# A change to a kernel

A Trainium2 kernel in Tile. Each change is traced through the code before it is run; then its result is given, and at the end why.

## The inputs

From the reference program:

~~~python
D_MODEL = 1024
BATCH = 1
SEQ = 1024
DEPTH = 2
N_MIXERS = 2
Q_BLOCK = 128
EPS = 1e-6
POS_OFFSET_MAX = 4096
MLA_HEADS = 16
MLA_NOPE = 64
MLA_ROPE = 32
MLA_V = 64
MLA_Q_RANK = 384
MLA_KV_RANK = 256
ROPE_BASE = 10000.0
MLA_GATE = MLA_HEADS * MLA_V
MLA_IN = MLA_Q_RANK + MLA_KV_RANK + MLA_ROPE + MLA_GATE
DIFF_HD = 64
DIFF_HEADS = D_MODEL // (2 * DIFF_HD)
DIFF_W = DIFF_HEADS * 2 * DIFF_HD
DIFF_IN = 4 * DIFF_W
N_MLA = (DEPTH + 1) // 2
N_DIFF = DEPTH // 2
kernel_name = "hybrid_mla_diffattn_adaln_encoder"
_drawn_inputs = setup_inputs
def setup_inputs(seed: int = 0) -> dict:
    key = jax.random.key(seed)
    ks = jax.random.split(key, 24)
    f32 = jnp.float32
    D = D_MODEL
    def nrm(k, shape, fan_in):
        return jax.random.normal(k, shape, f32) * (fan_in ** -0.5)
    def gain(k, shape):
        return 1.0 + 0.02 * jax.random.normal(k, shape, f32)
    x = jax.random.normal(ks[0], (BATCH, SEQ, D), f32)
    c = jax.random.normal(ks[1], (BATCH, D), f32)
    offs = jax.random.randint(ks[2], (BATCH, 1), 0, POS_OFFSET_MAX, dtype=jnp.int32)
    positions = (offs + jnp.arange(SEQ, dtype=jnp.int32)[None, :]).astype(jnp.int32)
    return {
        "x": x,
        "c": c,
        "positions": positions,
        "ada_w": nrm(ks[3], (DEPTH, D, 3 * D), D),
        "ada_b": 0.02 * jax.random.normal(ks[4], (DEPTH, 3 * D), f32),
        "norm_g": gain(ks[5], (DEPTH, D)),
        "mla_w_in": nrm(ks[6], (N_MLA, D, MLA_IN), D),
        "mla_q_norm_g": gain(ks[7], (N_MLA, MLA_Q_RANK)),
        "mla_w_q_up": nrm(ks[8], (N_MLA, MLA_Q_RANK, MLA_HEADS * (MLA_NOPE + MLA_ROPE)), MLA_Q_RANK),
        "mla_kv_norm_g": gain(ks[9], (N_MLA, MLA_KV_RANK)),
        "mla_w_kv_up": nrm(ks[10], (N_MLA, MLA_KV_RANK, MLA_HEADS * (MLA_NOPE + MLA_V)), MLA_KV_RANK),
        "mla_w_o": nrm(ks[11], (N_MLA, MLA_GATE, D), MLA_GATE),
        "diff_w_in": nrm(ks[12], (N_DIFF, D, DIFF_IN), D),
        "diff_lq1": 0.1 * jax.random.normal(ks[13], (N_DIFF, DIFF_HD), f32),
        "diff_lk1": 0.1 * jax.random.normal(ks[14], (N_DIFF, DIFF_HD), f32),
        "diff_lq2": 0.1 * jax.random.normal(ks[15], (N_DIFF, DIFF_HD), f32),
        "diff_lk2": 0.1 * jax.random.normal(ks[16], (N_DIFF, DIFF_HD), f32),
        "diff_head_g": gain(ks[17], (N_DIFF, 2 * DIFF_HD)),
        "diff_w_o": nrm(ks[18], (N_DIFF, DIFF_W, D), DIFF_W),
        "final_g": gain(ks[19], (D,)),
    }
def setup_inputs(seed=0):
    import zlib
    import numpy as np
    out = dict(_drawn_inputs(seed))
    spreads = {}
    factors = {'ada_b': 2.768,
     'norm_g': 5.533,
     'mla_q_norm_g': 8.0,
     'mla_kv_norm_g': 8.0,
     'diff_lq1': 3.784,
     'diff_lk1': 5.814,
     'diff_lq2': 3.726,
     'diff_lk2': 5.218,
     'diff_head_g': 8.0,
     'final_g': 2.822}
    for name, (base, spread) in spreads.items():
        noise = np.random.default_rng([zlib.crc32(name.encode()), seed]).standard_normal(out[name].shape)
        drawn = base * np.exp(spread * noise) if base else spread * noise
        out[name] = __import__('jax').numpy.asarray(drawn.astype(out[name].dtype))
    for name, factor in factors.items():
        out[name] = (out[name] * factor).astype(out[name].dtype)
    return out
~~~

## The kernel

This version passes the check below. Parts that the changes do not touch are left out, as marked.

~~~python
import math
from contextlib import ExitStack
import concourse.bass as bass
import concourse.tile as tile
from concourse import mybir
from concourse.masks import make_identity
F32 = mybir.dt.float32
F32R = mybir.dt.float32r
I32 = mybir.dt.int32
AF = mybir.ActivationFunctionType
ALU = mybir.AluOpType
AX = mybir.AxisListType
PSUM = bass.MemoryType.PSUM
DRAM = bass.MemoryType.DRAM
P = 128
D = 1024
# ... lines 17 to 19 left out
QR, KVR, ROPE = 384, 256, 32
LAT = QR + KVR + ROPE
H0, NOPE, HV = 16, 64, 64
QK0 = NOPE + ROPE
# ... lines 24 to 38 left out
    for _ in range(7):
# ... lines 40 to 45 left out
def body(tc, x, c, positions, ada_w, ada_b, norm_g, mla_w_in, mla_q_norm_g, mla_w_q_up,
         mla_kv_norm_g, mla_w_kv_up, mla_w_o, diff_w_in, diff_lq1, diff_lk1, diff_lq2,
         diff_lk2, diff_head_g, diff_w_o, final_g, out, dbg=None):
    nc = tc.nc
    ctx = ExitStack()
    with ctx:
# ... lines 52 to 54 left out
        psp = ctx.enter_context(tc.tile_pool(name="ps", bufs=2, space=PSUM))
# ... lines 56 to 61 left out
        def page(shape=(P, D), dt=F32, name="pg"):
            return pgp.tile(list(shape), dt, tag="pg", name=nm(name))
        def S_():
            return psp.tile([P, 2, 512], F32, tag="S", name=nm("S"))
# ... lines 66 to 68 left out
            return psp.tile([P, 512], F32, tag="A", name=nm("A"))
        def cl(n, tag, bufs=2, dt=F32):
            return col.tile([P, n], dt, tag=tag, bufs=bufs, name=nm(tag))
        def cst(shape, name, dt=F32):
            return const.tile(list(shape), dt, name=name)
        V, A, G, T = nc.vector, nc.scalar, nc.gpsimd, nc.tensor
# ... lines 75 to 82 left out
        def lo(eng, o, i, h):
            (V if eng == "V" else G).tensor_tensor(o, i, f(h), op=ALU.subtract)
        def rsqrt_steps(v, y, t):
# ... lines 86 to 89 left out
            for _ in range(3):
# ... lines 91 to 94 left out
                V.scalar_tensor_tensor(y, t, 1.5, y, op0=ALU.add, op1=ALU.mult)
                yield 1
        def rsqrt(v, n):
            y, t = cl(n, f"rsy{n}"), cl(n, f"rst{n}")
            for _ in rsqrt_steps(v, y, t):
# ... lines 100 to 107 left out
        class Rows:
            def __init__(self, name):
                self.name = name
                self.t = {}
            def alloc(self, hf, js=range(4)):
                for j in js:
                    for z in range(2):
                        self.t[z, hf, j] = page((P, 2, 512), F32R, self.name)
            def half(self, z, k, hf):
                return self.t[z, hf, k // 2][:, k % 2, :]
            def tile(self, z, k, st):
                return self.half(z, k, st // 4)[:, (st % 4) * P:(st % 4 + 1) * P]
# ... lines 120 to 125 stand in the diff
        pi = page((P, 3, P), I32, "scratch")
        prow, pint = pi[0:8, 0], pi[0:8, 1:3]
        cT, colsT, posT = cst([P, 8], "cT"), cst([P, 72], "colsT"), cst([P, 24], "posT")
        gq, gkv = colsT[:, 64:67], colsT[:, 67:69]
# ... lines 130 to 139 left out
        def small_columns():
            A.activation(ce, crow, AF.Tanh, scale=0.5)
            V.tensor_scalar(ce, ce, 0.5, 0.5, op0=ALU.mult, op1=ALU.add)
            V.tensor_tensor(ce, ce, crow, op=ALU.mult)
            tp = T_()
            T.transpose(tp[:, 0:8], ce, ident[0:8, 0:8])
            V.tensor_copy(cT, tp[:, 0:8])
            tp = T_()
            T.transpose(tp[:, 0:69], rows[0:69, :], ident[0:69, 0:69])
            V.tensor_copy(colsT[:, 0:69], tp[:, 0:69])
            V.tensor_scalar(pint[:, 0, :], prow, 16, None, op0=ALU.arith_shift_right)
            V.tensor_scalar(pint[:, 1, :], prow, 65535, None, op0=ALU.bitwise_and)
            V.tensor_copy(pfl[:, 0, :], prow)
            V.tensor_copy(pfl[:, 1:3, :], pint)
            tp = T_()
            for j in range(3):
                T.transpose(tp[:, j * 8:j * 8 + 8], pfl[:, j, :], ident[0:8, 0:8])
            V.tensor_copy(posT, tp[:, 0:24])
# ... lines 158 to 164 stand in the diff
                (V if e == "V" else G).tensor_scalar(src[j], src[j], r[:, j:j + 1], 1.0, op0=ALU.mult, op1=ALU.mult)
        def transpose4(xn, kt):
            tp = T_()
            for j in range(4):
# ... lines 169 to 182 stand in the diff
                tp = T_()
                for i in range(4):
                    T.transpose(tp[:, i * P:(i + 1) * P], acc[:, (4 * j + i) * P:(4 * j + i + 1) * P], ident)
                V.tensor_reduce(red[:, part, 4 * j:4 * j + 4], tp.rearrange("p (a b) -> p a b", b=P),
                                axis=AX.X, op=ALU.add)
        def ada_cols(layer, res):
            red = cst([P, 2, 8], f"ada{layer}")
            for part in range(2):
                for acc in ada_acc(layer, part):
                    yield
                ada_red(acc, red, part)
            b, a = red[:, 0, :], red[:, 1, :]
            V.tensor_tensor(red.rearrange("p a b -> p (a b)"), red.rearrange("p a b -> p (a b)"), ab[layer], op=ALU.add)
            V.scalar_tensor_tensor(a, a, 1.0, ng[layer], op0=ALU.add, op1=ALU.mult)
            res += [a, b]
            yield
        def ada_gate(layer, res):
            for acc in ada_acc(layer, 2):
                yield
            g = page(name="gate")
            nc.sync.dma_start(g[0:1, :], ada_b[layer:layer + 1, 2 * D:3 * D])
            V.tensor_tensor(acc[0:1, :], acc[0:1, :], g[0:1, :], op=ALU.add)
            for j in range(2):
                tp = A_()
                T.matmul(tp, ones, acc[:, j * 512:(j + 1) * 512], start=True, stop=True)
# ... lines 208 to 220 stand in the diff
            return (lambda k, s: tiles[k // kn][0][:, k % kn, s]), (lambda k, s: tiles[k // kn][1][:, k % kn, s])
        def silu_of(ps, o, n):
            e = page(name="sig")[:, 0:n]
# ... lines 224 to 232 stand in the diff
            return h_, l_
        def o_split(oT, og, hf, k):
            src = og[k][:, hf * 512:(hf + 1) * 512]
            hi("A", oT.half(0, k, hf), src)
            lo("V", oT.half(1, k, hf), src, oT.half(0, k, hf))
        def out_mm(ps, st, oT, wo, ks):
            for n in range(2):
                cn = slice(n * 512, (n + 1) * 512)
                for k in ks:
                    T.matmul(ps[:, n], oT.tile(0, k, st), wo[k][0][:, cn], start=k == 0, stop=False)
                    T.matmul(ps[:, n], oT.tile(0, k, st), wo[k][1][:, cn], start=False, stop=False)
                    T.matmul(ps[:, n], oT.tile(1, k, st), wo[k][0][:, cn], start=False, stop=k == 7)
        def project_out(st, oT, wo, gate, res, o, ps=None):
            if ps is None:
                ps = S_()
                out_mm(ps, st, oT, wo, range(8))
            V.tensor_tensor(o, ps.rearrange("p a b -> p (a b)"), gate, op=ALU.mult)
            G.tensor_tensor(o, o, res, op=ALU.add)
        def pump(g, n=1):
            for _ in range(n):
                if next(g, 0) == 0:
                    return
        NL = LAT // 2
        xt = []
        for st in range(8):
            t = page(name="x")
            nc.sync.dma_start(t, x[0, st * P:(st + 1) * P, :])
# ... lines 260 to 273 stand in the diff
            u = (k * 2 + n) * 2 + z
            if u // 3 == len(wlp):
                wlp.append(page((P, 3, NL), F32R, "wlp"))
            return wlp[u // 3][:, u % 3, :]
        ab0 = cst([P, 2, 8], "ab0")
        hT = Rows("hT")
        acc3 = [S_(), S_(), (A_(), A_())]
        half = lambda ps, n: (ps[n][:, 0:NL] if isinstance(ps, tuple) else ps[:, n, 0:NL])
        def lat_mm(ps, st, ks):
            for n in range(2):
                for k in ks:
                    o = half(ps, n)
# ... lines 286 to 311 stand in the diff
            tp = T_()
            for i in range(4):
                T.transpose(tp[:, i * P:(i + 1) * P], acc[:, i // 2, (i % 2) * P:(i % 2 + 1) * P], ident)
            cs = slice(2 * c, 2 * c + 2)
            V.tensor_reduce(ab0[:, :, cs], tp.rearrange("p (q a b) -> p q a b", q=2, b=P), axis=AX.X, op=ALU.add)
            V.tensor_tensor(ab0[:, :, cs], ab0[:, :, cs], ab[0].rearrange("p (a b) -> p a b", b=8)[:, :, cs], op=ALU.add)
            V.scalar_tensor_tensor(ab0[:, 1, cs], ab0[:, 1, cs], 1.0, ng[0][:, cs], op0=ALU.add, op1=ALU.mult)
            for hf in range(2):
                hT.alloc(hf, (c,))
                for kt in (2 * c, 2 * c + 1):
                    sl = slice(hf * 512, (hf + 1) * 512)
# ... lines 323 to 335 stand in the diff
        ang, inv = tr[:, 0], tr[:, 4, 0]
        for i, v in enumerate(INV_FREQ):
            G.memset(inv[:, i:i + 1], v)
        V.tensor_tensor(ang, posT[:, 0:8].unsqueeze(2).to_broadcast([P, 8, 16]),
                        inv.unsqueeze(1).to_broadcast([P, 8, 16]), op=ALU.mult)
        trig = []
        for i, off in enumerate((0.25, 0.0)):
            kk, r = tr[:, 3], tr[:, 1 + i]
            V.tensor_scalar(kk, ang, 0.5 / math.pi, off, op0=ALU.mult, op1=ALU.add)
            V.tensor_scalar(kk, kk, ROUND, None, op0=ALU.add)
            V.tensor_scalar(kk, kk, ROUND, None, op0=ALU.subtract)
            src = ang
            for p in two_pi_parts():
                V.scalar_tensor_tensor(r, kk, -p, src, op0=ALU.mult, op1=ALU.add)
                src = r
            if off:
                V.tensor_scalar(r, r, 0.5 * math.pi, None, op0=ALU.add)
            V.tensor_scalar(r, r, 3.1415925, -3.1415925, op0=ALU.min, op1=ALU.max)
# ... lines 354 to 363 stand in the diff
                ps = acc3[st]
            else:
                ps = S_()
                lat_mm(ps, st, range(8))
            t = page((P, LAT), name="lat")
            if isinstance(ps, tuple):
                for n in range(2):
# ... lines 371 to 380 stand in the diff
            G.tensor_tensor(tmp[:, 0:16], x1, cc, op=ALU.mult)
            G.tensor_tensor(tmp[:, 16:32], x2, sn, op=ALU.mult)
            G.tensor_tensor(tmp[:, 32:48], x1, sn, op=ALU.mult)
            G.tensor_tensor(tmp[:, 48:64], x2, cc, op=ALU.mult)
            G.tensor_tensor(krs[:, j, 0:16], tmp[:, 0:16], tmp[:, 16:32], op=ALU.subtract)
            G.tensor_tensor(krs[:, j, 16:32], tmp[:, 32:48], tmp[:, 48:64], op=ALU.add)
        def lat_norm(hf):
            lat, sq, sk, krs = lats[hf]
            ms = cl(8, "msl")
            V.tensor_scalar(ms[:, 0:4], sq, 1.0 / QR, EPS, op0=ALU.mult, op1=ALU.add)
            V.tensor_scalar(ms[:, 4:8], sk, 1.0 / KVR, EPS, op0=ALU.mult, op1=ALU.add)
            r = rsqrt(ms, 8)
            for j in range(4):
                G.tensor_scalar(lat[j][:, 0:QR], lat[j][:, 0:QR], r[:, j:j + 1], 1.0, op0=ALU.mult, op1=ALU.mult)
                G.tensor_scalar(lat[j][:, QR:QR + KVR], lat[j][:, QR:QR + KVR], r[:, 4 + j:5 + j], 1.0, op0=ALU.mult, op1=ALU.mult)
# ... lines 396 to 407 stand in the diff
        def gate_tile(w):
            wh, wlo = w
            o = page(name="og")
            al = slice(0, P)
            ps = S_()
            for hf in range(2):
                mm3(ps[:, hf], range(8), lambda k: wh(k, al), lambda k: wlo(k, al),
                    lambda k: hT.half(0, k, hf), lambda k: hT.half(1, k, hf))
            silu_of(ps.rearrange("p a b -> p (a b)"), o, D)
            og.append(o)
        def trig_T():
            res = []
            for src in (cosA, sinA):
                dst, rep = page(name="trigT"), page((P, 8, 8, 16), name="rep")
                for st in range(8):
                    V.tensor_scalar(rep[:, st], src[:, st].unsqueeze(1).to_broadcast([P, 8, 16]), SC0, None, op0=ALU.mult)
                for hf in range(2):
# ... lines 425 to 427 left out
                    A.activation(dst[:, hf * 512:(hf + 1) * 512], tp, AF.Copy)
                res.append(dst)
            return res
        RD = drp.tile([2, H0, ROPE, D], F32R, name="RD")
        def rope_weights(g):
            rwh, rwl = page((P, 3, 2, 8, 16), F32R, "rwh"), page((P, 3, 2, 8, 16), F32R, "rwl")
            for pr in range(4):
                h0 = g * 8 + 2 * pr
                raw = page((P, 3, 2, QK0), name="qraw")
                nc.sync.dma_start(raw.rearrange("p a b c -> p a (b c)"),
                                  mla_w_q_up[0, :, h0 * QK0:(h0 + 2) * QK0].rearrange("(j p) n -> p j n", p=P))
                for X in range(2):
                    s_ = raw[:, :, :, NOPE + X * 16:NOPE + X * 16 + 16]
                    d_ = slice(2 * pr, 2 * pr + 2)
                    hi("P", rwh[:, :, X, d_, :], s_)
                    lo("P", rwl[:, :, X, d_, :], s_, rwh[:, :, X, d_, :])
            w_ = lambda t, k, X: t[:, k, X].rearrange("p a b -> p (a b)")
            return (lambda k, X: w_(rwh, k, X)), (lambda k, X: w_(rwl, k, X))
        def rope_half(g, w, hf):
            sl = slice(hf * 512, (hf + 1) * 512)
            px = []
            for X in range(2):
                ps = A_()
                mm3(ps, range(3), lambda k: w[0](k, X), lambda k: w[1](k, X),
                    lambda k: latH[k][:, sl], lambda k: latL[k][:, sl])
                px.append(ps)
            m, m2 = page((P, 2, 512), name="rm"), page((P, 2, 512), name="rm")
            rh, rl = page((P, 2, 512), F32R, "rh"), page((P, 2, 512), F32R, "rl")
            V.tensor_tensor(m[:, 0], px[0], cosT[:, sl], op=ALU.mult)
            V.tensor_tensor(m[:, 1], px[0], sinT[:, sl], op=ALU.mult)
            V.tensor_tensor(m2[:, 0], px[1], sinT[:, sl], op=ALU.mult)
            V.tensor_tensor(m2[:, 1], px[1], cosT[:, sl], op=ALU.mult)
            G.tensor_tensor(m[:, 0], m[:, 0], m2[:, 0], op=ALU.subtract)
            G.tensor_tensor(m[:, 1], m[:, 1], m2[:, 1], op=ALU.add)
            hi("A", rh, m)
            lo("P", rl, m, rh)
# ... lines 464 to 488 stand in the diff
            elif m in (1, 4):
                rw = rope_weights(m // 4)
            elif m in (2, 3, 5, 6):
                g, hf = divmod(m - 2 - (m > 4), 2)
                rope_half(g, rw, hf)
            if m == 4:
                pump(ada, 99)
# ... lines 496 to 511 stand in the diff
                for i in range(4):
                    Vt[4 * qd + i] = page((P, 8, P), F32R, "V2")
            ps = A_()
            for j in range(2):
                st = 2 * s2 + j
                sl = slice(st * P, (st + 1) * P)
                mm3(ps[:, j * 256:(j + 1) * 256], range(2), lambda k: latH[3 + k][:, sl],
                    lambda k: latL[3 + k][:, sl], lambda k: w[:, 0, k], lambda k: w[:, 1, k])
            pv = ps.rearrange("p (a b c) -> p a b c", a=2, b=4)
            for i in range(4):
                t = Vt[4 * qd + i]
                h_, l_ = t[:, 2 * s2:2 * s2 + 2, 0:64], t[:, 2 * s2:2 * s2 + 2, 64:128]
# ... lines 524 to 530 stand in the diff
                              mla_w_q_up[0, :, h0 * QK0:(h0 + 2) * QK0].rearrange("(j p) n -> p j n", p=P))
# ... lines 532 to 541 stand in the diff
        def q_half(pr, qw, hf):
            ps = A_()
            mm3(ps, range(3), lambda k: qw(0, k), lambda k: qw(1, k),
                lambda k: latH[k][:, hf * 512:(hf + 1) * 512], lambda k: latL[k][:, hf * 512:(hf + 1) * 512])
            for i in range(2):
                h = 2 * pr + i
                q = Qt[h, hf] = page((QK0, 2, 512), F32R, "Q")
                for z in range(2):
                    nc.sync.dma_start(f(q[NOPE:QK0, z]), f(RD[z, h, :, hf * 512:(hf + 1) * 512]))
                src = ps[i * 64:(i + 1) * 64, :]
                A.activation(q[0:64, 0], src, AF.Copy, scale=SC0)
                V.scalar_tensor_tensor(q[0:64, 1], src, SC0, f(q[0:64, 0]), op0=ALU.mult, op1=ALU.subtract)
        def k_half(pr, kw, hf):
            sl = slice(hf * 512, (hf + 1) * 512)
            ps = A_()
            mm3(ps, range(2), lambda k: kw(0, k), lambda k: kw(1, k), lambda k: latH[3 + k][:, sl], lambda k: latL[3 + k][:, sl])
            for i in range(2):
                b = (2 * pr + i) % 3
                src = ps[i * 64:(i + 1) * 64, :]
                hi("A", Kh[b][0:64, sl], src)
                V.tensor_tensor(Kl[b][0:64, sl], src, f(Kh[b][0:64, sl]), op=ALU.subtract)
        def transpose_unit(p, pth, ptl, j, n):
            tp = T_()
            for i in range(4):
                kt = 4 * n + i
                T.transpose(tp[:, i * P:(i + 1) * P], p[:, kt * P:(kt + 1) * P], ident)
            return tp
        def split_unit(tp, pth, ptl, j, n):
            src = tp.rearrange("p (a b) -> p a b", b=P)
# ... lines 571 to 573 left out
        class Unit0:
            def __init__(self, u):
                self.h, self.qt = divmod(u, 8)
            def scores(self):
                q = Qt[self.h, self.qt // 4]
                b = self.h % 3
                sl = slice((self.qt % 4) * P, (self.qt % 4 + 1) * P)
                self.ps = S_()
                for n in range(2):
                    kn = slice(n * 512, (n + 1) * 512)
# ... lines 584 to 595 left out
        class Chunk:
# ... lines 597 to 600 left out
            def split(self, unit, tps, between=lambda: None):
                for n in range(2):
                    if n:
                        between()
                    if unit.qt % 2 == 0:
                        self.h[n], self.l[n] = page((P, 4, 256), F32R, "pth"), page((P, 4, 256), F32R, "ptl")
                    split_unit(tps[n], self.h, self.l, unit.qt % 2, n)
        def pv0(h, ch):
            v = Vt[h]
            ps = A_()[:, 0:256]
            for kt in range(8):
                T.matmul(ps, v[:, kt, :], ch.h[kt // 4][:, kt % 4, :], start=kt == 0, stop=False)
                T.matmul(ps, v[:, kt, :], ch.l[kt // 4][:, kt % 4, :], start=False, stop=kt == 7)
            return ps
        def out0(h, qc, ps):
            r = slice((h % 2) * 64, (h % 2) * 64 + 64)
            ro = slice(64 - (h % 2) * 64, 128 - (h % 2) * 64)
            sl = slice(qc * 256, (qc + 1) * 256)
            t = cl(256, "ot")
            A.activation(t[r, :], ps[ro, :], AF.Copy)
            V.tensor_tensor(t[r, :], ps[r, :], t[r, :], op=ALU.add)
            G.tensor_tensor(og[h // 2][r, sl], t[r, :], og[h // 2][r, sl], op=ALU.mult)
        fill = {}
        def at(step, fn):
            fill.setdefault(step, []).append(fn)
# ... lines 626 to 634 stand in the diff
                else:
# ... lines 636 to 646 stand in the diff
            nc.sync.dma_start(f(Kh[i][NOPE:QK0, :]), f(Kh[0][NOPE:QK0, :]))
            nc.sync.dma_start(f(Kl[i][NOPE:QK0, :]), f(Kl[0][NOPE:QK0, :]))
        for hf in range(2):
            k_half(0, kw, hf)
        for hf in range(2):
            q_half(0, qw, hf)
        for i in range(4):
            v_rows(0, i)
        NU = 8 * H0
# ... lines 656 to 667 stand in the diff
        with tc.manual_schedule(engines=MAN):
            for u in range(-2, NU + 2):
                if u + 2 < NU:
                    units[u + 2].scores()
                if 0 <= u + 1 < NU:
# ... lines 673 to 677 left out
                if 0 <= u < NU:
                    tps = chunks[u // 2].transposes(units[u])
                if u + 2 < NU:
                    units[u + 2].maximum()
                if 0 <= u < NU:
# ... lines 683 to 687 left out
        X1 = drp.tile([D, D], F32, name="X1")
        VD = drp.tile([2, D, D], F32R, name="VD")
        GD = drp.tile([D, D], F32, name="GD")
        QD = drp.tile([H1, 2, P, D], F32R, name="QD")
        KD = drp.tile([H1, 2, P, D], F32R, name="KD")
        hT = Rows("hT")
# ... lines 694 to 710 left out
        def v_unit(cq, s2, w):
# ... lines 712 to 716 left out
            src = ps.rearrange("p (a b) -> p a b", b=256)
# ... lines 718 to 746 left out
        def load1(h):
# ... lines 748 to 760 left out
            for z in range(2):
                t = page((P, 8, P), F32R, "Vd")
                nc.sync.dma_start(f(t), f(VD[z, :, h * P:(h + 1) * P]).rearrange("(j p) n -> p j n", p=P))
                v.append(t)
# ... lines 765 to 768 left out
        o_split(oT, og, 0, 7)
        res = res_tile(x[0], 0)
        x1 = []
        oT.alloc(1)
        for st in range(4):
            rn = res_tile(x[0], st + 1)
            x1.append(out_rows0(st, res))
            res = rn
            for k in (2 * st, 2 * st + 1):
                o_split(oT, og, 1, k)
        xn = x1
        norm_rows(xn, "P")
        x1 = []
        for st in range(4, 8):
            rn = res_tile(x[0], st + 1) if st < 7 else None
            x1.append(out_rows0(st, res))
            res = rn
# ... lines 786 to 805 stand in the diff
            elif i < 12:
                pr, is_q = divmod(i - 4, 2)
                for h in (2 * pr, 2 * pr + 1):
                    qk_unit(QD if is_q else KD, h, w, is_q)
                pump(gg, 2)
# ... lines 811 to 813 left out
            if i == 10:
                hg = page((P, P), name="hg")
                nc.sync.dma_start(hg, diff_head_g[0:1, :].to_broadcast([P, P]))
                G.tensor_scalar(hg, hg, 1.0 - LINIT, 1.0, op0=ALU.mult, op1=ALU.mult)
            if i == 1:
# ... lines 819 to 822 left out
                lsum = cst([1, 2], "lsum")
# ... lines 824 to 826 left out
                V.tensor_reduce(lsum, ltmp, axis=AX.X, op=ALU.add)
                A.activation(lsum, lsum, AF.Exp)
                nlam1 = cst([1, 1], "nlam1")
# ... lines 830 to 844 left out
            if 2 <= i < 10:
                qt = i - 2
# ... lines 847 to 854 left out
        class Unit1:
# ... lines 856 to 859 left out
            def scores(self, c_):
                qq, k1, k2 = heads[self.h][0:3]
                sl = slice(self.qt * P, (self.qt + 1) * P)
                ps = self.ps[c_] = S_()
                for n in range(2):
                    kn = slice(n * 512, (n + 1) * 512)
                    T.matmul(ps[:, n], qq[c_][:, sl], k1[c_][:, kn], start=True, stop=False)
                    T.matmul(ps[:, n], qq[c_][:, sl], k2[c_][:, kn], start=False, stop=True)
            def maximum(self, c_):
# ... lines 869 to 871 left out
                V.tensor_tensor_reduce(out=p, in0=pf, in1=dist[self.qt], op0=ALU.subtract, op1=ALU.max,
                                       scale=1.0, scalar=-3.0e38, accum_out=m)
# ... lines 874 to 877 left out
            def exp(self, c_):
# ... lines 879 to 881 left out
                A.activation(p, p, AF.Exp, bias=self.m[c_],
                             scale=2.0 ** -(self.h + 1),
                             accum_out=L0[self.h][:, self.qt:self.qt + 1] if c_ == 0 else self.l1)
            def ratio(self):
                l1 = self.l1
                V.reciprocal(l1, l1)
                nxt = units[self.u + 1] if self.u + 1 < NU else None
                if nxt:
                    nxt.neg(0)
                V.scalar_tensor_tensor(l1, L0[self.h][:, self.qt:self.qt + 1], nlam, l1, op0=ALU.mult, op1=ALU.mult)
            def combine(self):
                p0, p1 = self.p
                G.tensor_scalar(p1, p1, self.l1, 1.0, op0=ALU.mult, op1=ALU.mult)
                G.tensor_tensor(p0, p0, p1, op=ALU.add)
                self.p = p0
        def pv1(acc, h, ch, n):
            v = heads[h][3]
            ps = acc[:, 0:256]
# ... lines 900 to 904 left out
        def out1(h, qc, t):
            tp = A_()
            for j in range(2):
                T.transpose(tp[:, j * P:(j + 1) * P], t[:, j * P:(j + 1) * P], ident)
# ... lines 909 to 916 stand in the diff
            V.tensor_tensor(ms, l0, l0, op=ALU.mult)
            yield 1
            V.tensor_scalar(ss, ss, 1.0 / P, None, op0=ALU.mult)
            yield 1
            V.scalar_tensor_tensor(ms, ms, EPS, ss, op0=ALU.mult, op1=ALU.add)
            yield 1
            yield from rsqrt_steps(ms, y, t)
            for qt in range(8):
                V.scalar_tensor_tensor(o[:, qt], o[:, qt], y[:, qt:qt + 1], g[:, qt], op0=ALU.mult, op1=ALU.mult)
                if qt % 2:
                    yield 1
        def finish1b(h):
            o = O1[h]
            ot = page(name="ogT")
            for n in range(2):
                tp = A_()
                for i in range(4):
                    T.transpose(tp[:, i * P:(i + 1) * P], o[:, 4 * n + i], ident)
# ... lines 935 to 941 stand in the diff
        with tc.manual_schedule(engines=MAN):
            fin = iter(())
            for u in range(-3, NU + 4):
                if 0 <= u + 2 < NU:
                    units[u + 2].maximum(0)
                if 0 <= u + 1 < NU:
# ... lines 948 to 950 left out
                if 0 <= u + 2 < NU:
                    units[u + 2].maximum(1)
                    units[u + 2].exp(0)
                pump(fin)
                if u % 8 == 4 and u // 8 + 1 < H1:
                    heads[u // 8 + 1] = load1(u // 8 + 1)
                if 2 <= u < NU + 2:
                    ch = u // 2 - 1
                    if u % 2 == 0:
                        acc = A_()
                    pv1(acc, ch // 4, chunks[ch], u % 2)
                if 0 <= u < NU:
                    tps = chunks[u // 2].transposes(units[u])
                if 0 <= u + 3 < NU:
                    if (u + 3) % 8 == 0:
                        h = (u + 3) // 8
                        O1[h], SS[h], L0[h] = page((P, 8, P), name="o"), cl(8, "oss", 3), cl(8, "l0", 3)
                    units[u + 3].scores(0)
                    units[u + 3].scores(1)
                if 0 <= u + 1 < NU:
                    units[u + 1].combine()
                pump(fin)
                if 0 <= u < NU:
                    chunks[u // 2].split(units[u], tps, lambda: pump(fin))
                if 0 <= u + 2 < NU:
                    units[u + 2].exp(1)
                if 4 <= u < NU + 4 and u % 2 == 0:
                    ch = u // 2 - 2
                    out1(ch // 4, ch % 4, t)
                if 2 <= u < NU + 2 and u % 2 == 1:
                    t = cl(256, "ot")
                    A.activation(t, acc[:, 0:256], AF.Copy)
                if u >= 10 and u % 8 == 2:
                    fin = finish1(u // 8 - 1)
# ... lines 985 to 992 stand in the diff
        fg = page(name="fg")
        nc.sync.dma_start(fg, final_g.unsqueeze(0).to_broadcast([P, D]))
        part = [S_(), S_()]
        for st in range(2):
            out_mm(part[st], st, oT, wo, range(7))
        for _ in fin:
            pass
        finish1b(7)
        o_split(oT, og, 0, 7)
        for st in range(2):
            out_mm(part[st], st, oT, wo, (7,))
        oT.alloc(1)
        for k in range(8):
            o_split(oT, og, 1, k)
# ... lines 1007 to 1017 stand in the diff
            nc.sync.dma_start(out[0, st * P:(st + 1) * P, :], o)
INS=['x','c','positions','ada_w','ada_b','norm_g','mla_w_in','mla_q_norm_g','mla_w_q_up','mla_kv_norm_g','mla_w_kv_up','mla_w_o','diff_w_in','diff_lq1','diff_lk1','diff_lq2','diff_lk2','diff_head_g','diff_w_o','final_g']
def kernel(**inputs):
# ... lines 1021 to 1025 left out
    nc = bacc.Bacc("TRN2", target_bir_lowering=False, num_devices=1)
    arrays, args = {}, []
    for name in INS:
        a = np.ascontiguousarray(inputs[name])
# ... lines 1030 to 1036 stand in the diff
~~~

## The check

Each version is built for the chip and then run in the instruction-level simulator with its race detector on. The run must end, and the outputs must be finite and agree with the reference within bounds. A version can fail by a data race, a semaphore race, a deadlock, NaN or inf, wrong values, a read of memory that it has not written, or a refusal by the build. The simulator fills memory that was never written with NaN and refuses most reads of bytes that still belong to an earlier tile. Tile gives a tile its slot at its first write; tiles of one tag take their slots in the order in which the code first writes them, while other ready work may be reordered; a deadlock over slots is found when the kernel is built.

## Change 1, to the kernel above

~~~diff
--- before.py
+++ after.py
@@ -120,6 +120,7 @@
         ident = cst([P, P], "ident")
         make_identity(nc, ident)
         ones = cst([P, P], "ones")
+        junk = cst([P, D], "junk", mybir.dt.bfloat16)
         G.memset(ones, 1.0)
         sc = page((P, 8, P), name="scratch")
         crow, ce, rows, pfl = sc[0:8, 0], sc[0:8, 1], sc[0:72, 2], sc[0:8, 3:6]
@@ -158,7 +159,7 @@
         def norm_rows(src, e):
             ss, ms = cl(4, "ss"), cl(4, "ms")
             for j in range(4):
-                A.activation(page(name="junk"), src[j], AF.Square, accum_out=ss[:, j:j + 1])
+                A.activation(junk, src[j], AF.Square, accum_out=ss[:, j:j + 1])
             V.tensor_scalar(ms, ss, 1.0 / D, EPS, op0=ALU.mult, op1=ALU.add)
             r = rsqrt(ms, 4)
             for j in range(4):
@@ -169,14 +170,20 @@
                 T.transpose(tp[:, j * P:(j + 1) * P], xn[j][:, kt * P:(kt + 1) * P], ident)
             return tp
         def ada_acc(layer, part):
+            def load(k):
+                w = page(name="adaw")
+                nc.sync.dma_start(w, ada_w[layer, k * P:(k + 1) * P, part * D:(part + 1) * D])
+                return w
+            w = load(0)
+            yield w
             acc = page(name="acc")
             for k in range(8):
-                w = page(name="adaw")
-                nc.sync.dma_start(w, ada_w[layer, k * P:(k + 1) * P, part * D:(part + 1) * D])
+                wn = load(k + 1) if k < 7 else None
                 if k == 0:
                     V.tensor_scalar(acc, w, cT[:, 0:1], None, op0=ALU.mult)
                 else:
                     V.scalar_tensor_tensor(acc, w, cT[:, k:k + 1], acc, op0=ALU.mult, op1=ALU.add)
+                w = wn
                 yield acc
         def ada_red(acc, red, part):
             for j in range(2):
@@ -208,13 +215,19 @@
                 A.activation(g[:, j * 512:(j + 1) * 512], tp, AF.Copy)
             res.append(g)
             yield
-        def wcols(w, c0, n):
-            tiles = []
+        def wload(w, c0, n):
             kn = D // n
+            raws = []
             for kk in range(8 // kn):
                 raw = page((P, kn, n), name="wraw")
                 nc.sync.dma_start(raw, w[kk * kn * P:(kk + 1) * kn * P, c0:c0 + n].rearrange("(j p) n -> p j n", p=P))
-                h_, l_ = page((P, kn, n), F32R, "wh"), page((P, kn, n), F32R, "wl")
+                raws.append(raw)
+            return raws, kn
+        def wsplit(raws, kn):
+            tiles = []
+            for raw in raws:
+                shape = (P, kn, D // kn)
+                h_, l_ = page(shape, F32R, "wh"), page(shape, F32R, "wl")
                 hi("V", h_, raw)
                 lo("P", l_, raw, h_)
                 tiles.append((h_, l_))
@@ -224,9 +237,11 @@
             A.activation(e, ps, AF.Tanh, scale=0.5)
             G.tensor_scalar(e, e, 0.5, 0.5, op0=ALU.mult, op1=ALU.add)
             V.tensor_tensor(o, ps, e, op=ALU.mult)
-        def wo_tile(w, k, e):
+        def wo_load(w, k):
             raw = page(name="woraw")
             nc.sync.dma_start(raw, w[k * P:(k + 1) * P, :])
+            return raw
+        def wo_split(raw, e):
             h_, l_ = page(dt=F32R, name="woh"), page(dt=F32R, name="wol")
             hi(e, h_, raw)
             lo("P", l_, raw, h_)
@@ -260,14 +275,15 @@
             xt.append(t)
             if st == 3:
                 small_loads()
-        xnT = [page(name="xnT") for _ in range(8)]
+        small_columns()
         for hf in range(2):
-            xn = xt[4 * hf:4 * hf + 4]
-            norm_rows(xn, "V")
+            norm_rows(xt[4 * hf:4 * hf + 4], "V")
+        xnT = []
+        for hf in range(2):
             for kt in range(8):
-                A.activation(xnT[kt][:, hf * 512:(hf + 1) * 512], transpose4(xn, kt), AF.Copy)
-            if hf == 0:
-                small_columns()
+                if hf == 0:
+                    xnT.append(page(name="xnT"))
+                A.activation(xnT[kt][:, hf * 512:(hf + 1) * 512], transpose4(xt[4 * hf:4 * hf + 4], kt), AF.Copy)
         ab1, gate0, gate1 = [], [], []
         wlp = []
         def wlat(k, n, z):
@@ -286,26 +302,30 @@
                     T.matmul(o, hT.tile(0, k, st), wlat(k, n, 0), start=k == 0, stop=False)
                     T.matmul(o, hT.tile(0, k, st), wlat(k, n, 1), start=False, stop=False)
                     T.matmul(o, hT.tile(1, k, st), wlat(k, n, 0), start=False, stop=k == 7)
-        def ada_part(c):
-            acc = page((P, 2, 256), name="acc")
+        def ada_load(c):
+            ws = []
             for kk in range(2):
-                ws = []
                 for part in (0, 1):
                     w = page((P, 4, 256), name="adaw")
                     nc.sync.dma_start(w, ada_w[0, kk * 512:(kk + 1) * 512, part * D + c * 256:part * D + (c + 1) * 256]
                                       .rearrange("(j p) n -> p j n", p=P))
                     ws.append(w)
-                for i in range(4):
-                    k = 4 * kk + i
-                    for part in (0, 1):
-                        w, a = ws[part][:, i], acc[:, part]
-                        if k == 0:
-                            V.tensor_scalar(a, w, cT[:, 0:1], None, op0=ALU.mult)
-                        else:
-                            V.scalar_tensor_tensor(a, w, cT[:, k:k + 1], a, op0=ALU.mult, op1=ALU.add)
             for kt in (2 * c, 2 * c + 1):
                 w = page((P, 2, NL), name="wlat")
                 nc.sync.dma_start(w.rearrange("p a b -> p (a b)"), mla_w_in[0, kt * P:(kt + 1) * P, 0:LAT])
+                ws.append(w)
+            return ws
+        def ada_part(c, ws):
+            acc = page((P, 2, 256), name="acc")
+            for k in range(8):
+                for part in (0, 1):
+                    w, a = ws[2 * (k // 4) + part][:, k % 4], acc[:, part]
+                    if k == 0:
+                        V.tensor_scalar(a, w, cT[:, 0:1], None, op0=ALU.mult)
+                    else:
+                        V.scalar_tensor_tensor(a, w, cT[:, k:k + 1], a, op0=ALU.mult, op1=ALU.add)
+            for kt in (2 * c, 2 * c + 1):
+                w = ws[4 + kt - 2 * c]
                 for n in range(2):
                     hi("A", wlat(kt, n, 0), w[:, n])
                     lo("P", wlat(kt, n, 1), w[:, n], wlat(kt, n, 0))
@@ -323,13 +343,16 @@
                     t = page((P, 512), name="ht")
                     a, b = ab0[:, 1, kt:kt + 1], ab0[:, 0, kt:kt + 1]
                     A.activation(hT.half(0, kt, hf), xnT[kt][:, sl], AF.Identity, scale=a, bias=b)
-                    G.tensor_scalar(t, xnT[kt][:, sl], a, b, op0=ALU.mult, op1=ALU.add)
-                    lo("V", hT.half(1, kt, hf), t, hT.half(0, kt, hf))
-        ada_part(0)
-        for c_ in range(1, 4):
-            ada_part(c_)
-            for st in range(3):
-                lat_mm(acc3[st], st, (2 * c_ - 2, 2 * c_ - 1))
+                    A.activation(t, xnT[kt][:, sl], AF.Identity, scale=a, bias=b)
+                    lo("P" if kt % 2 else "V", hT.half(1, kt, hf), t, hT.half(0, kt, hf))
+        ws = [ada_load(0), ada_load(1)]
+        for c_ in range(4):
+            ada_part(c_, ws[c_])
+            if c_ + 2 < 4:
+                ws.append(ada_load(c_ + 2))
+            if c_:
+                for st in range(3):
+                    lat_mm(acc3[st], st, (2 * c_ - 2, 2 * c_ - 1))
         for st in range(3):
             lat_mm(acc3[st], st, (6, 7))
         tr = page((P, 5, 8, 16), name="trig")
@@ -354,10 +377,10 @@
             A.activation(r, r, AF.Sin)
             trig.append(r)
         cosA, sinA = trig
-        latH, latL, lats = [], [], {}
+        latH, latL, Kh, Kl, lats = [], [], [], [], {}
         def latents(st):
-            if st % 4 == 0:
-                lats[st // 4] = [], cl(4, "ssq"), cl(4, "ssk"), cl(128, "krs").rearrange("p (a b) -> p a b", b=32)
+            if st // 4 not in lats:
+                lats[st // 4] = [None] * 4, cl(4, "ssq"), cl(4, "ssk"), cl(128, "krs").rearrange("p (a b) -> p a b", b=32)
             lat, sq, sk, krs = lats[st // 4]
             j = st % 4
             if st < 3:
@@ -371,10 +394,9 @@
                     V.tensor_copy(t[:, n * NL:(n + 1) * NL], half(ps, n))
             else:
                 V.tensor_copy(t.rearrange("p (a b) -> p a b", b=NL), ps[:, :, 0:NL])
-            jk = page((P, QR), name="junk")
-            A.activation(jk, t[:, 0:QR], AF.Square, accum_out=sq[:, j:j + 1])
-            A.activation(jk[:, 0:KVR], t[:, QR:QR + KVR], AF.Square, accum_out=sk[:, j:j + 1])
-            lat.append(t)
+            A.activation(junk[:, 0:QR], t[:, 0:QR], AF.Square, accum_out=sq[:, j:j + 1])
+            A.activation(junk[:, 0:KVR], t[:, QR:QR + KVR], AF.Square, accum_out=sk[:, j:j + 1])
+            lat[j] = t
             x1, x2 = t[:, QR + KVR:QR + KVR + 16], t[:, QR + KVR + 16:LAT]
             cc, sn = cosA[:, st], sinA[:, st]
             tmp = cl(64, "krt")
@@ -396,12 +418,18 @@
             sl = slice(hf * 512, (hf + 1) * 512)
             for i in range(5):
                 tp = transpose4(lat, i)
+                if hf == 0:
+                    latH.append(page(dt=F32R, name="latH"))
+                    latL.append(page(dt=F32R, name="latL"))
                 g = gq[:, i:i + 1] if i < 3 else gkv[:, i - 3:i - 2]
                 A.activation(latH[i][:, sl], tp, AF.Copy, scale=g)
                 V.scalar_tensor_tensor(latL[i][:, sl], tp, g, f(latH[i][:, sl]), op0=ALU.mult, op1=ALU.subtract)
             tp = T_()
             for j in range(4):
                 T.transpose(tp[0:ROPE, j * P:(j + 1) * P], krs[:, j, :], ident)
+            if hf == 0:
+                Kh.append(page((QK0, D), F32R, "Kh"))
+                Kl.append(page((QK0, D), F32R, "Kl"))
             hi("A", Kh[0][NOPE:QK0, sl], tp[0:ROPE, :])
             V.tensor_tensor(Kl[0][NOPE:QK0, sl], tp[0:ROPE, :], f(Kh[0][NOPE:QK0, sl]), op=ALU.subtract)
         og = []
@@ -464,25 +492,25 @@
             for z, t in ((0, rh), (1, rl)):
                 for X in range(2):
                     nc.sync.dma_start(f(RD[z, g * 8:(g + 1) * 8, X * 16:(X + 1) * 16, sl]), f(t[:, X, :]))
-        gcols = lambda m: wcols(mla_w_in[0], LAT + m * P, P)
-        for st in range(4):
+        gload = lambda m: wload(mla_w_in[0], LAT + m * P, P) if m < 8 else None
+        for st in range(3, 6):
             latents(st)
-        latH += [page(dt=F32R, name="latH") for _ in range(5)]
-        latL += [page(dt=F32R, name="latL") for _ in range(5)]
-        Kh, Kl = [page((QK0, D), F32R, "Kh")], [page((QK0, D), F32R, "Kl")]
-        for st in range(4, 6):
-            latents(st)
+            if st == 3:
+                for j in range(3):
+                    latents(j)
+        raws = [gload(0), gload(1)]
         lat_norm(0)
         for st in range(6, 8):
             latents(st)
-        w = gcols(0)
+        w = wsplit(*raws[0])
         ada = ada_cols(1, ab1)
         rw = None
         for m in range(8):
-            wn = gcols(m + 1) if m + 1 < 8 else None
+            raws.append(gload(m + 2))
+            pump(ada, 4)
+            wn = wsplit(*raws[m + 1]) if m + 1 < 8 else None
             gate_tile(w)
             w = wn
-            pump(ada, 4)
             if m == 0:
                 lat_norm(1)
                 cosT, sinT = trig_T()
@@ -496,16 +524,18 @@
         A1, B1 = ab1
         Vt = {}
         Vw = {}
-        def v_weights(qd):
+        def v_load(qd):
             raw = page((P, 2, 4, P), name="vraw")
             nc.sync.dma_start(raw.rearrange("p a b c -> p a (b c)"),
                               mla_w_kv_up[0, :, qd * 512:(qd + 1) * 512].rearrange("(j p) n -> p j n", p=P))
+            return raw
+        def v_split(raw):
             w = page((P, 2, 2, 256), F32R, "vw")
             for k in range(2):
                 o = lambda z: w[:, z, k].rearrange("p (a b) -> p a b", b=64)
                 hi("P", o(0), raw[:, k, :, 64:128])
                 lo("P", o(1), raw[:, k, :, 64:128], o(0))
-            Vw[qd] = w
+            return w
         def v_rows(qd, s2):
             w = Vw[qd]
             if s2 == 0:
@@ -524,7 +554,7 @@
                 hi("A", h_, pv[:, :, i])
                 V.tensor_tensor(l_, pv[:, :, i], f(h_), op=ALU.subtract)
         Qt = {}
-        def qk_weights(pr):
+        def qk_load(pr):
             h0 = 2 * pr
             raw = page((P, 3, 2, QK0), name="qraw")
             nc.sync.dma_start(raw.rearrange("p a b c -> p a (b c)"),
@@ -532,10 +562,12 @@
             kraw = page((P, 2, 2, P), name="kraw")
             nc.sync.dma_start(kraw.rearrange("p a b c -> p a (b c)"),
                               mla_w_kv_up[0, :, h0 * P:(h0 + 2) * P].rearrange("(j p) n -> p j n", p=P))
+            return raw, kraw
+        def qk_split(raw, kraw):
             qw = page((P, 2, 3, 2, 64), F32R, "qw")
-            kw = page((P, 2, 2, 2, 64), F32R, "kw")
             hi("P", qw[:, 0], raw[:, :, :, 0:64])
             lo("P", qw[:, 1], raw[:, :, :, 0:64], qw[:, 0])
+            kw = page((P, 2, 2, 2, 64), F32R, "kw")
             hi("P", kw[:, 0], kraw[:, :, :, 0:64])
             lo("P", kw[:, 1], kraw[:, :, :, 0:64], kw[:, 0])
             return (lambda z, k: qw[:, z, k].rearrange("p a b -> p (a b)")), (lambda z, k: kw[:, z, k].rearrange("p a b -> p (a b)"))
@@ -626,9 +658,8 @@
         W0 = {}
         for pr in range(1, H0 // 2):
             b = 16 * (pr - 1)
-            def load(pr=pr):
-                W0[pr] = qk_weights(pr)
-            at(b + 4, load)
+            at(b + 3, lambda pr=pr: W0.update({pr: qk_load(pr)}))
+            at(b + 5, lambda pr=pr: W0.update({pr: qk_split(*W0[pr])}))
             for i, (which, hf) in enumerate((("k", 0), ("k", 1), ("q", 0), ("q", 1))):
                 if which == "k":
                     at(b + 7 + 2 * i, lambda pr=pr, hf=hf: k_half(pr, W0[pr][1], hf))
@@ -636,11 +667,13 @@
                     at(b + 7 + 2 * i, lambda pr=pr, hf=hf: q_half(pr, W0[pr][0], hf))
         for qd in range(1, H0 // 4):
             b = 32 * qd - 16
-            at(b - 1, lambda qd=qd: v_weights(qd))
+            at(b - 3, lambda qd=qd: Vw.update({qd: v_load(qd)}))
+            at(b - 1, lambda qd=qd: Vw.update({qd: v_split(Vw[qd])}))
             for i, s in enumerate((1, 3, 5, 15)):
                 at(b + s, lambda qd=qd, i=i: v_rows(qd, i))
-        v_weights(0)
-        qw, kw = qk_weights(0)
+        vw, qkw = v_load(0), qk_load(0)
+        qw, kw = qk_split(*qkw)
+        Vw[0] = v_split(vw)
         for i in (1, 2):
             Kh.append(page((QK0, D), F32R, "Kh"))
             Kl.append(page((QK0, D), F32R, "Kl"))
@@ -656,12 +689,13 @@
         units = [Unit0(u) for u in range(NU)]
         chunks = [Chunk() for _ in range(NU // 2)]
         MAN = {mybir.EngineType.Activation, mybir.EngineType.DVE, mybir.EngineType.Pool}
-        wo, oT = [], Rows("oT")
+        wo, wor, oT = [], [], Rows("oT")
         gg = ada_gate(0, gate0)
-        for i in range(9):
-            at(NU - 20 + i, lambda: pump(gg))
+        for i in range(11):
+            at(NU - 19 + i, lambda: pump(gg))
         for k in range(8):
-            at(NU - 16 + 2 * k, lambda k=k: wo.append(wo_tile(mla_w_o[0], k, "A")))
+            at(NU - 16 + 2 * k, lambda k=k: wor.append(wo_load(mla_w_o[0], k)))
+            at(NU - 15 + 2 * k, lambda k=k: wo.append(wo_split(wor[k], "A")))
         at(NU - 4, lambda: oT.alloc(0))
         for k in range(7):
             at(NU - 4 + k // 2, lambda k=k: o_split(oT, og, 0, k))
@@ -786,20 +820,24 @@
             if st == 4:
                 h1_half(xn, 0)
         cols = [(2 * D + i * 256) for i in range(4)] + [i * 256 for pr in range(4) for i in (4 + pr, pr)] + [(3 * D + i * 256) for i in range(4)]
-        wc = lambda i: wcols(diff_w_in[0], cols[i], 256) if i < 16 else None
-        w = wc(0)
+        wc = lambda i: wload(diff_w_in[0], cols[i], 256) if i < 16 else None
+        wr = wc(0)
+        w = wsplit(*wr)
+        wr = wc(1)
         xn = x1
         norm_rows(xn, "P")
         v_unit(0, 0, w)
         v_unit(0, 1, w)
         h1_half(xn, 1)
-        wn = wc(1)
+        wn = wsplit(*wr)
+        wr = wc(2)
         for s2 in (2, 3):
             v_unit(0, s2, w)
         gg = ada_gate(1, gate1)
         hg = None
         for i in range(1, 16):
-            w, wn = wn, wc(i + 1)
+            w, wn = wn, wsplit(*wr) if wr else None
+            wr = wc(i + 2)
             if i < 4:
                 for s2 in range(4):
                     v_unit(i, s2, w)
@@ -909,8 +947,7 @@
             A.activation(O1[h][:, 2 * qc:2 * qc + 2, :], tp[:, 0:256].rearrange("p (a b) -> p a b", b=P), AF.Copy)
             for j in range(2):
                 qt = 2 * qc + j
-                jk = cl(128, "ojk")
-                A.activation(jk, tp[:, j * P:(j + 1) * P], AF.Square, accum_out=SS[h][:, qt:qt + 1])
+                A.activation(junk[:, 0:P], tp[:, j * P:(j + 1) * P], AF.Square, accum_out=SS[h][:, qt:qt + 1])
         def finish1(h):
             ss, l0, o, g = SS[h], L0[h], O1[h], heads[h][4]
             ms, t, y = cl(8, "oms"), cl(8, "ort"), cl(8, "ory")
@@ -935,7 +972,7 @@
                 A.activation(ot[:, n * 512:(n + 1) * 512], tp, AF.Copy)
             og.append(ot)
         og, O1, SS, L0 = [], {}, {}, {}
-        wo, oT = [], Rows("oT")
+        wo, wor, oT = [], [], Rows("oT")
         NU = 8 * H1
         units = [Unit1(u) for u in range(NU)]
         chunks = [Chunk() for _ in range(NU // 2)]
@@ -985,8 +1022,10 @@
                 if u >= 8 and u % 8 == 1 and u > 9:
                     pump(fin, 99)
                     finish1b(u // 8 - 2)
-                if u >= NU - 8 and u < NU:
-                    wo.append(wo_tile(diff_w_o[0], u - NU + 8, "A"))
+                if NU - 8 <= u < NU:
+                    wor.append(wo_load(diff_w_o[0], u - NU + 8))
+                if NU - 7 <= u < NU + 1:
+                    wo.append(wo_split(wor[u - NU + 7], "A"))
         oT.alloc(0)
         for k in range(7):
             o_split(oT, og, 0, k)
@@ -1007,11 +1046,11 @@
         res = res_tile(X1, 0)
         for st in range(8):
             rn = res_tile(X1, st + 1) if st < 7 else None
-            o, jk = page(name="x2"), page(name="jk")
+            o = page(name="x2")
             project_out(st, oT, wo, gate1[0], res, o, part[st] if st < 2 else None)
             res = rn
             ss = cl(1, "fss")
-            A.activation(jk, o, AF.Square, accum_out=ss)
+            A.activation(junk, o, AF.Square, accum_out=ss)
             V.tensor_scalar(ss, ss, 1.0 / D, EPS, op0=ALU.mult, op1=ALU.add)
             r = rsqrt(ss, 1)
             V.scalar_tensor_tensor(o, o, r, fg, op0=ALU.mult, op1=ALU.mult)
@@ -1030,7 +1069,7 @@
         arrays[f"in_{name}_dram"] = a
         args.append(nc.dram_tensor(f"in_{name}_dram", a.shape, mybir.dt.from_np(a.dtype), kind="ExternalInput").ap())
     args.append(nc.dram_tensor("out_0_dram", (1,1024,1024), mybir.dt.float32, kind="ExternalOutput").ap())
-    with tile.TileContext(nc) as tc:
+    with tile.TileContext(nc, schedule_with_timeline_sim=True) as tc:
         body(tc, *args)
     r = run_bass_kernel_spmd(nc, [arrays], core_ids=[0])
     return r.results[0]["out_0_dram"]
~~~

### Trace

1. The diff in order.
   - `junk` becomes a const bf16 [128,1024] tile, 2 KiB per partition. It replaces the `pg` pages in `norm_rows`, `latents` and the final loop, and the `col` tile `ojk`.
   - `ada_acc` prefetches one weight page and yields one extra time.
   - `wcols` is split into `wload`/`wsplit`, and `wo_tile` into `wo_load`/`wo_split`.
   - `small_columns()` moves ahead of the norms, and `xnT` pages are created later.
   - `ada_part` is split into `ada_load` (6 `pg` pages) and the arithmetic, with two loads ahead. The low-half source now comes from ScalarE.
   - `latents` uses `lats` as a 4-slot list, and its call order becomes 3, 0, 1, 2, 4, 5. It touches PSUM tags `S` and `A` and SBUF tag `pg`.
   - `latH`, `latL`, `Kh[0]`, `Kl[0]` are created inside `lat_norm(0)`.
   - Gate weights load two ahead. `v_weights`/`qk_weights` are split, and the fill steps are shifted.
   - `ada_gate(0)` gets 11 pumps. Weight loads in layer 1 come one step earlier.
   - `TileContext` gets `schedule_with_timeline_sim=True`.

2. `junk`: every writer is `A.activation(..., AF.Square, accum_out=...)`. Is a bf16 output legal? The destination is SBUF, ScalarE computes in fp32, and the accumulators `ss`, `sq`, `sk`, `SS[h]` are default-F32 columns. Nobody reads `junk`, and all its writers are on one in-order engine. Shapes: [128,1024], `junk[:, 0:QR]` = 384, `0:KVR` = 256, `0:P` = 128, each matching its input. No fault is found.

3. `ada_acc`: the first `next` loads k=0 and yields `w`. Trip k=0 loads 1, uses page 0 and yields `acc`. Trip 3 loads 4 and uses 3. Trip 7 loads nothing, uses page 7 and yields `acc`. That is nine yields, the last value being `acc`, so `ada_red(acc, red, part)` gets the sum. `ada_cols` has 2·9+1 = 19 yields against 4·4 pumps by m=3 plus `pump(ada, 99)` at m=4, which comes before `A1, B1 = ab1`. `ada_gate(0)` appends on its tenth resume, and eleven pumps cover NU−19..NU−9. `ada_gate(1)` gets two pumps on each of i=4..11, 16 in all. Counts are sufficient.

4. Start-up: `small_columns()` writes `cT` and `colsT` before `ada_part` reads `cT[:, k:k+1]`. Its sources come from `small_loads()` at st==3, already called. Each `xnT[kt]` is appended at hf=0 before its half is written, and hf=1 fills columns 512..1023. All eight pages are complete before `ada_part`.

5. `ada_load(c)` order is kk0/part0, kk0/part1, kk1/part0, kk1/part1, then two `wlat`. The index `2 * (k // 4) + part` gives 0,1 for k=0..3 and 2,3 for k=4..7; `4 + kt - 2 * c` gives 4,5. Loads 0,1 precede part 0; load 2 follows part 0, load 3 follows part 1. `lat_mm` for k pairs 0..5 follows parts 1..3, and (6,7) comes last. Each group starts at k==0 and stops at k==7, so the accumulation is the same as before.

6. PSUM at that point: the pool is `tile_pool(name="ps", bufs=2, space=PSUM)`, and `S_()` returns `[P, 2, 512]` F32, two banks, under tag `S` with no override. So `S` has exactly two slots. `acc3 = [S_(), S_(), (A_(), A_())]` takes both through `acc3[0]` and `acc3[1]`, first written by `lat_mm`. They stay occupied until their last readers, the copies into the `lat` page inside `latents(0)` and `latents(1)`.

7. The new call order is `for st in range(3, 6): latents(st)`, with `for j in range(3): latents(j)` only after `latents(3)`. Trip st=3 goes to the else branch: `ps = S_()`, `lat_mm(ps, st, range(8))`. That is a third `S` tile while both slots are held. Does it just wait? Its first matmul needs `acc3[0]` or `acc3[1]` to be released, meaning the copy of `latents(0)` or `latents(1)` has run. Those copies are on VectorE and are emitted later, but the inputs of both are complete, so a reordering scheduler might pull them forward.

8. Test of that escape: the copy's destination is `t = page((P, LAT), name="lat")`, and `page` always uses `tag="pg"`. Tiles of one tag are first written in code order. In code order the `lat` page of st=3, written by `V.tensor_copy(t.rearrange(...), ps[:, :, 0:NL])`, comes before the pages of st=0 and st=1. Hence:
   - the page of st=0 cannot get its first write before the page of st=3;
   - the page of st=3 is written from the new `ps`, which needs its matmuls;
   - those matmuls need an `S` slot;
   - the `S` slot frees only after the copy into the page of st=0 or st=1.

   The cycle closes regardless of how many `pg` slots exist. The st=2 tile lies in tag `A` and frees no `S` slot. In the old order 0, 1, 2, 3, the copies of st=0 and 1 came ahead of the third `S_()`, so both slots freed.

9. Could anything free `S` earlier? The final `lat_mm(acc3[st], st, (6, 7))` still writes both tiles, and the only printed readers are those in `latents`. The `lats` edit (`st // 4 not in lats`, `lat[j] = t`) shows st=3 really runs first and handles only the Python bookkeeping, not the slot.

10. Remaining places. `lat_norm(0)` creates `latH`/`latL` for i=0..4 and `Kh[0]`/`Kl[0]` at hf=0, before any read. It runs after `latents(5)`, when `lat[0..3]` are filled. Gate loads: `raws` holds 0,1 and appends m+2; `wsplit(*raws[m + 1])` stops at m=6, and the None entries 8,9 are never unpacked. W0: load at b+3, split at b+5, first use b+7. V: load b−3, split b−1, use b+1. `wor[k]` loads at NU−16+2k and splits one step later, last at NU−1. Layer 1: split at u=NU−7..NU uses indices 0..7, all loaded. In the `cols` loop, `wsplit(*wr) if wr else None` ends at i=15. The `pg` slot count is in left-out lines, so the extra prefetched pages cannot be summed against it; the Trainium skill does not say what `schedule_with_timeline_sim` does.

11. Forecast: the operand forms traced appear legal and values and indices line up, but the third `S` tile of `latents(3)` waits on copies that tag order `pg` puts behind it. This holds on every schedule and should be found while building, before simulation: a deadlock over slots.

Verdict before the run: it deadlocks (chance of passing: 6 in 100).

### Result

The version deadlocked.

~~~text
DeadlockException: Deadlock detected!
Tile S_129_745 (needed by I-746, InstMatmult from kernel.py::302) is waiting for a slot of tag 'S' of pool 'ps' (bufs=2); all of that tag's slots are held by S_46_277, S_47_278.
If the tiles on a line above must be live at the same time, raise bufs= for their tag or give some of them another tag.
  line 1072, in kernel: with tile.TileContext(nc, schedule_with_timeline_sim=True) as tc:
~~~

## Trying a fix

Steps 7 and 8 found this fault. S_129_745 is the third `S` tile, from `latents(3)`; I-746 is its first matmul in `lat_mm`, line 302. S_46_277 and S_47_278 are `acc3[0]` and `acc3[1]`. Their copies must precede it, so the calls need ascending order.

~~~diff
--- before.py
+++ after.py
@@ -494,9 +494,6 @@
                     nc.sync.dma_start(f(RD[z, g * 8:(g + 1) * 8, X * 16:(X + 1) * 16, sl]), f(t[:, X, :]))
         gload = lambda m: wload(mla_w_in[0], LAT + m * P, P) if m < 8 else None
-        for st in range(3, 6):
+        for st in range(6):
             latents(st)
-            if st == 3:
-                for j in range(3):
-                    latents(j)
         raws = [gload(0), gload(1)]
         lat_norm(0)
~~~

With calls 0 to 5 in order, the copies of `latents(0)` and `latents(1)` take their `pg` pages first and release both `S` slots before `latents(3)` needs one. The `lats` bookkeeping works in either order. The remaining risk is a fault hidden so far: the two-ahead gate loads and other prefetched pages raise the demand on `pg`, whose slot count is not printed. The rest of the change traces cleanly, so a pass is more likely than not. Chance of passing: 77 in 100.

The patched version passed the check.

The run confirms that calls 0 to 5 in order pass the check, with the rest of the change kept; the patched version was not run on a chip. The patch cures the fault for the check and gives up only the early turn of `latents(3)`. "Their copies must precede it" and "so the calls need ascending order" are too strong: one freed `S` slot suffices, so `latents(0)` before `latents(3)` would do. No run tested that order.

## Why change 1 failed

When all slots of its tag are held, a tile waits for a slot until the last use of a tile that holds one has ended, here the copy that reads it. When the freeing copy writes a page of a shared tag, first-write order can put that copy behind the waiting tile. The slot count and call order come from the code, the first-write rule from the check's description. Before the change, `for st in range(4)` put the draining calls 0 and 1 ahead of the third `S_()`.

On a chip. The build stops while the instructions are being ordered, so no program exists and nothing reaches a chip.

The trace in hindsight. The forecast of the trace was right. Step 8 decided it: step 7 left open that a scheduler might pull the copies forward, and step 8 closed that with the shared tag `pg`. The counts that hold on recount are two `S` slots, 19 yields of `ada_cols`, eleven pumps of `ada_gate(0)`, 16 of `ada_gate(1)` and six pages per `ada_load`.

Step 1 says that weight loads in layer 1 come one step earlier. That holds for the `diff_w_in` loads from `wc(1)` on; the `diff_w_o` loads keep their steps, and their splits come one step later.

Step 10 left the `pg` slot total open because its line is left out, and step 4 rested on the unprinted body of `small_loads()`. The patched version keeps the extra prefetches, the bf16 `junk` and `schedule_with_timeline_sim=True`, so its pass settles those doubts for the check.

To carry over. When a change reorders calls that release tiles, in PSUM or in SBUF, count who holds each slot at the first new request. Then check whether each use that must end before a slot frees depends on that request, for example by its data, by the order that a `manual_schedule` fixes on its engine, or because it first writes a tile of a tag whose earlier tile depends on that request.
